# A change to a kernel

A Trainium2 kernel in Tile. Each change is traced through the code before it is run; then its result is given, and at the end why.

## The inputs

From the reference program:

~~~python
D_MODEL = 1024
BATCH = 1
SEQ = 1024
DEPTH = 1
DEC_BATCH = 8
DEC_SEQ = 1
PAST_LEN = 8192
PAGE_SIZE = 128
MIX_W = D_MODEL
POOL_W = MIX_W // 2
RWKV_W = MIX_W - POOL_W
POOL_WINDOWS = (2, 4, 8, 16)
N_POOL_GROUPS = len(POOL_WINDOWS)
POOL_GC = POOL_W // N_POOL_GROUPS
POOL_BUF = max(POOL_WINDOWS) - 1
HEAD_DIM = 64
N_HEADS = RWKV_W // HEAD_DIM
W_LORA = 64
A_LORA = 64
G_LORA = 128
SHIFT_W = 3 * RWKV_W + W_LORA + A_LORA + G_LORA
IN_W = POOL_W + SHIFT_W
D_FF = 4 * D_MODEL
RMS_EPS = 1e-6
GN_EPS = 64e-5
NORM_EPS = 1e-12
kernel_name = 'hymba_pool_rwkv7_decode_step'
_first_inputs = setup_inputs
_narrow_inputs = setup_inputs
~~~

The reference program's inputs, by name, type and shape:

~~~text
x_prompt: float32 [1, 1024, 1024]
x_sample: float32 [8, 1, 1024]
state_wkv: float32 [1, 8, 8, 64, 64]
state_shift: float32 [1, 8, 1, 1792]
state_pool: float32 [1, 8, 15, 512]
norm1_g: float32 [1, 1024]
w_in: float32 [1, 1024, 2304]
shift_mu: float32 [1, 1792]
pool_w: float32 [1, 4, 128, 128]
pool_scale: float32 [1, 512]
w0: float32 [1, 512]
w_lora_up: float32 [1, 64, 512]
a0: float32 [1, 512]
a_lora_up: float32 [1, 64, 512]
g_lora_up: float32 [1, 128, 512]
k_k: float32 [1, 512]
k_a: float32 [1, 512]
r_k: float32 [1, 8, 64]
ln_x_g: float32 [1, 512]
ln_x_b: float32 [1, 512]
w_out: float32 [1, 1024, 1024]
norm2_g: float32 [1, 1024]
w_up: float32 [1, 1024, 4096]
w_down: float32 [1, 4096, 1024]
norm_f_g: float32 [1024]
~~~

## The kernel

This version passes the check below.

~~~python
from contextlib import ExitStack
import numpy as np
import concourse.bass as bass
from concourse import mybir
F32 = mybir.dt.float32
F32R = mybir.dt.float32r
AF = mybir.ActivationFunctionType
ALU = mybir.AluOpType
AX = mybir.AxisListType
PSUM = bass.MemoryType.PSUM
DRAM = bass.MemoryType.DRAM
P = 128
D = 1024
NP = 1024
NDEC = 8
T = NP + NDEC
BLK = [(0, 512), (512, 260), (772, 260)]
SEG = [(0, 256), (256, 256), (512, 256), (768, 264)]
HALF = [(0, 512), (512, 520)]
KT = D // P
NJ = 14
BIG = 1.0e38
LEAD = 600
LEADX = 300
LEADS = 1000
LEADW = 0
LEADE = 200
LEADI = 500
LEADJ = 500
NMA = 4
NRKV = 2
NWR = 4
NWH = 6
NX = 2
QUEUE = 1
ORDER = """R0 S0 R1 S1 P00 I0 Q P01 C0 I1 P02 C1 R2 S2 R3 T S3 L I2 R4 C2 I3 R5 C3 S4 S5 I4 R6 C4 I5 R7 C5 S6 S7 I6 P10 C6 I7 P11 P12 D"""
NBV = 4
NSEG = 4
V_G1, V_MU, V_PS, V_A0, V_KK, V_KA, V_RK, V_LG, V_LB, V_G2, V_GF, V_W0 = 0, 8, 22, 26, 30, 34, 38, 42, 46, 50, 58, 66
NVEC = 70
C_ID, C_MS, C_BO, C_CJ, C_ON, C_D = 0, 128, 256, 384, 512, 640
C_RC = C_D + 520
NCONST = C_RC + 64
def shape_constants():
    c = np.zeros((P, NCONST), np.float32)
    p = np.arange(P)
    s = p % 64
    c[:, C_ID:C_ID + 128] = np.eye(P)
    t = np.arange(64)
    c[:, C_MS:C_MS + 64] = s[:, None] < t[None, :]
    c[:, C_MS + 64:C_MS + 128] = s[:, None] <= t[None, :]
    same = (p[:, None] // 64) == (p[None, :] // 64)
    c[:, C_BO:C_BO + 128] = same
    c[:, C_CJ:C_CJ + 128] = np.eye(P) - same / 64.0
    c[:, C_ON:C_ON + 128] = 1.0
    c[:, C_D:C_D + 520] = np.arange(520) % 65 > 0
    for g, w in enumerate((2, 4, 8, 16)):
        c[:, C_RC + 16 * g:C_RC + 16 * g + 16] = 1.0 / np.minimum(w, np.arange(16) + 1)
    return c
class Unit:
    def __init__(self, hp, half):
        self.hp, self.half = hp, half
        self.nm = f"{hp}_{half}"
class Block:
    def __init__(self, n):
        self.q, self.b = n // 2 % 2, n % 2 + 2 * (n // 4)
        self.nm = f"{self.q}_{self.b}"
        self.U, self.AR, self.RB, self.BKT = {}, {}, {}, {}
def build(nc, tc, I, O, dbg=None):
    with ExitStack() as ctx:
        _build(ctx, nc, tc, I, O, dbg or {})
def _build(ctx, nc, tc, I, O, dbg):
    V, A, PE, SY, GP = nc.vector, nc.scalar, nc.tensor, nc.sync, nc.gpsimd
    def f32(ap):
        return ap.bitcast(F32)
    def act(out, in_, func=AF.Copy, bias=0.0, scale=1.0, **k):
        A.activation(out, in_, func, bias=bias, scale=scale, **k)
    def open_pool(stack, name, bufs=1, **k):
        return stack.enter_context(tc.tile_pool(name=name, bufs=bufs, **k))
    R = (slice(0, 64), slice(64, 128))
    QM = (A, GP, SY)[QUEUE]
    A.preload_act_table_set("natural_log_exp_and_others")
    cp = open_pool(ctx, "const")
    wp = open_pool(ctx, "weights")
    ps_d = open_pool(ctx, "psd", 2, space=PSUM)
    ps_m = open_pool(ctx, "psm", 2, space=PSUM)
    dr = open_pool(ctx, "scratch", space=DRAM)
    mix_d = [[dr.tile([P, HALF[i][1]], F32, name=f"mix{k}_{i}") for i in range(2)] for k in range(KT)]
    cst = cp.tile([P, NCONST], F32, name="cst")
    vec = cp.tile([P, NVEC], F32, name="vec")
    SY.dma_start(vec, I["vecs"])
    ident = cst[:, C_ID:C_ID + 128]
    MS = cst[:, C_MS:C_MS + 128]
    BO = cst[:, C_BO:C_BO + 128]
    CJ = cst[:, C_CJ:C_CJ + 128]
    ON = cst[:, C_ON:C_ON + 128]
    DM = cst[:, C_D:C_D + 520]
    col = lambda base, i: vec[:, base + i:base + i + 1]
    sm = cp.tile([P, 4], F32, name="sm")
    for i, v in enumerate((1e-6, 1e-12, 64e-5, -0.5)):
        V.memset(sm[:, i:i + 1], v)
    EPS6, EPS12, EPSG, MHALF = (sm[:, i:i + 1] for i in range(4))
    ona = cp.tile([P, 26], F32, name="ona")
    omu, oka, na0, nw0 = ona[:, 0:14], ona[:, 14:18], ona[:, 18:22], ona[:, 22:26]
    V.tensor_scalar(omu, vec[:, V_MU:V_MU + 14], -1.0, 1.0, ALU.mult, ALU.add)
    V.tensor_scalar(oka, vec[:, V_KA:V_KA + 4], -1.0, 1.0, ALU.mult, ALU.add)
    V.tensor_scalar(nw0, vec[:, V_W0:V_W0 + 4], -1.0, None, ALU.mult)
    V.tensor_scalar(na0, vec[:, V_A0:V_A0 + 4], -1.0, None, ALU.mult)
    def rstd(out, ps, ms, tmp):
        act(ms, ps, AF.Identity, bias=EPS6, scale=1.0 / D)
        act(tmp, ms, AF.Ln)
        act(out, tmp, AF.Exp, scale=-0.5)
        V.tensor_tensor(tmp, out, out, op=ALU.mult)
        V.scalar_tensor_tensor(tmp, tmp, -0.5, ms, ALU.mult, ALU.mult)
        V.scalar_tensor_tensor(out, tmp, 1.5, out, ALU.add, ALU.mult)
    def sigm(out, in_, bias, scale, last_bias=0.0):
        act(out, in_, AF.Exp, bias=bias, scale=scale)
        V.tensor_scalar(out, out, BIG, None, ALU.min)
        act(out, out, AF.Ln, bias=1.0)
        act(out, out, AF.Exp, scale=-1.0, bias=last_bias)
    def weights(src, into=None):
        out = []
        n = int(np.prod(src.shape[1:]))
        for o in range(0, n, 512):
            w = min(512, n - o)
            raw = wp.tile([P, 512], F32, tag="wr", name="wr", bufs=NWR)
            if len(src.shape) > 2:
                GP.dma_start(raw.rearrange("p (m c) -> p m c", c=P), src)
            else:
                GP.dma_start(raw[:, :w], src[:, o:o + w])
            if into:
                h, l = into
            else:
                h = wp.tile([P, 512], F32R, tag="wh", name="wh", bufs=NWH)
                l = wp.tile([P, 512], F32R, tag="wl", name="wl", bufs=NWH)
            with tc.high_priority(offset=LEADW):
                act(h[:, :w], raw[:, :w])
                V.tensor_tensor(l[:, :w], raw[:, :w], f32(h[:, :w]), op=ALU.subtract)
            out += [(h[:, c:c + P], l[:, c:c + P]) for c in range(0, w, P)]
        return out
    def gemm(ps, w, ops):
        n = 3 * len(ops)
        i = 0
        for (h, l), (mh, ml) in zip(w, ops):
            for lhs, rhs in ((h, mh), (h, ml), (l, mh)):
                PE.matmul(ps, lhs, rhs, start=i == 0, stop=i == n - 1)
                i += 1
    st_left, st_x, st_s = ExitStack(), ExitStack(), ExitStack()
    zp = open_pool(st_left, "zp", reuse_waits="tile")
    rcp = open_pool(st_left, "rcp", reuse_waits="tile")
    ps_c = open_pool(st_left, "psc", 1, space=PSUM)
    pcs = ps_c.tile([P, 512], F32, name="pcs")
    ps_i = open_pool(st_left, "psi", 1, space=PSUM)
    ps_y = open_pool(st_left, "psy", 2, space=PSUM)
    s1 = open_pool(st_s, "s1", reuse_waits="tile")
    pp = open_pool(st_x, "pp", side="right", reuse_waits="tile")
    xp = open_pool(st_x, "xp", side="right", reuse_waits="tile")
    big = lambda nm, t="u0": pp.tile([P, 536], F32, tag="p" + t, name=nm)
    X = {}
    def token_block(b):
        c0, n = SEG[b]
        xh = xp.tile([P, KT, 264], F32R, tag="xh", name=f"xh{b}", bufs=NX)
        xl = xp.tile([P, KT, 264], F32R, tag="xl", name=f"xl{b}", bufs=NX)
        rs = xp.tile([P, 264], F32, tag="rs", name=f"rs{b}", bufs=NX)
        X[b] = (xh, xl, rs)
        acc = big(f"acc{b}", "f" if b % 2 else "e")[:, :512].rearrange("p (k t) -> p k t", k=2)
        raw = []
        def parts(k):
            if b == 0:
                xr = big(f"xr{b}_{k}", ("u0", "u1", "d0", "d1")[k // 2])
            elif b == 1:
                xr = s1.tile([P, 512 if k > 2 else 520], F32, tag=("w", "a", "t", "kk")[k // 2], name=f"xr{b}_{k}")
            else:
                xr = wp.tile([P, 512], F32, tag="wr", name=f"xr{b}_{k}", bufs=NWR)
            xr = xr[:, :512].rearrange("p (k t) -> p k t", k=2)
            raw.append(xr)
            SY.dma_start(xr, I["xT"][:, k:k + 2, c0:c0 + 256])
            for i in range(2):
                x, g, h = xr[:, i, :], col(V_G1, k + i), xh[:, k + i, :256]
                act(h, x, scale=g)
                V.scalar_tensor_tensor(xl[:, k + i, :256], x, g, f32(h), ALU.mult, ALU.subtract)
        def square(k):
            xr = raw[k // 2]
            if k:
                act(xr, xr, AF.Square)
                V.tensor_tensor(acc, acc, xr, op=ALU.add)
            else:
                act(acc, xr, AF.Square)
        for k in range(0, KT, 2):
            parts(k)
            if b > 1:
                square(k)
            if b == 0 and k == 2:
                yield
        yield
        if b < 2:
            for k in range(0, KT, 2):
                square(k)
        ss = (ps_i if b < 2 else ps_d).tile([P, 512], F32, tag="i" if b < 2 else "d", name=f"ss{b}")
        for i in range(2):
            PE.matmul(ss[:, :256], ON, acc[:, i, :], start=i == 0, stop=i == 1)
        if b == 3:
            xd, xg = (s1.tile([P, KT, NDEC], F32, tag=x, name=f"xd{x}") for x in ("t", "kk"))
            SY.dma_start(xd, I["xT"][:, :, NP:])
            V.tensor_tensor(xg, xd, vec[:, V_G1:V_G1 + 8].unsqueeze(2).to_broadcast([P, KT, NDEC]), op=ALU.mult)
            act(xh[:, :, 256:264], xg)
            V.tensor_tensor(xl[:, :, 256:264], xg, f32(xh[:, :, 256:264]), op=ALU.subtract)
            V.tensor_tensor(xg, xd, xd, op=ALU.mult)
            V.tensor_reduce(xd[:, 0, :], xg.rearrange("p k b -> p b k"), axis=AX.X, op=ALU.add)
            PE.matmul(ss[:, 256:264], ON, xd[:, 0, :], start=True, stop=True)
        ms, t = (s1.tile([P, 264], F32, tag="pr", name=f"{x}{b}", bufs=3) for x in ("ms", "tt"))
        with tc.high_priority(offset=LEADX if b > 1 else 0):
            rstd(rs[:, :n], ss[:, :n], ms[:, :n], t[:, :n])
        yield
    def project_block(m, w, b, use):
        n = SEG[b][1]
        first = m == 17 and b < 2
        ps = (ps_y if first else ps_d).tile([P, 512], F32, tag="y" if first else "d", name=f"pj{m}_{b}")
        gemm(ps[:, :n], w, [(X[b][0][:, k, :n], X[b][1][:, k, :n]) for k in range(KT)])
        with tc.high_priority(offset=LEADE):
            use(b, n, ps, X[b][2])
    ahead, late = {}, {}
    def project(m, half, use):
        w = ahead.pop(m, None) or weights(I["w_in"][m])
        for b in (2 * half, 2 * half + 1):
            if b in late:
                with tc.high_priority(offset=LEADX):
                    next(late.pop(b))
            project_block(m, w, b, use)
    tailU = zp.tile([P, 4, 23], F32, name="tailU")
    tailS = zp.tile([P, NJ, 9], F32, name="tailS")
    prevT = zp.tile([P, NJ, NDEC], F32, name="prevT")
    carry = zp.tile([P, NJ], F32, name="carry")
    def shifted(j, half, out):
        mu = col(V_MU, j)
        def use(b, n, ps, rs):
            l0 = 256 * (b % 2)
            pr = s1.tile([P, 264], F32, tag="pr", name=f"pr{j}_{b}", bufs=3)
            V.tensor_tensor(pr[:, :n], ps[:, :n], rs[:, :n], op=ALU.mult)
            act(out[:, l0:l0 + n], pr[:, :n], scale=omu[:, j:j + 1])
            d = out[:, l0 + 1:l0 + 256]
            V.scalar_tensor_tensor(d, pr[:, 0:255], mu, d, ALU.mult, ALU.add)
            if b:
                d = out[:, l0:l0 + 1]
                V.scalar_tensor_tensor(d, carry[:, j:j + 1], mu, d, ALU.mult, ALU.add)
            if b < 3:
                act(carry[:, j:j + 1], pr[:, 255:256])
            else:
                d = out[:, l0 + 256:l0 + 264]
                V.scalar_tensor_tensor(d, prevT[:, j, :], mu, d, ALU.mult, ALU.add)
                act(tailS[:, j, :], pr[:, 255:264])
        project(4 + j, half, use)
    wup, aup, lol = (zp.tile([P, 512], F32R, name=x) for x in ("wup", "aup", "lol"))
    glu = zp.tile([P, 512], F32, name="glu")
    Zt = {}
    def low_rank(half):
        n = HALF[half][1]
        z0 = big(f"z0{half}", "f")
        zw, za = (zp.tile([P, 520], F32R, tag=x, name=f"{x}{half}") for x in ("zw", "za"))
        z1 = zp.tile([P, 520], F32, tag="z1", name=f"z1{half}", bufs=2)
        shifted(12, half, z0)
        shifted(13, half, z1)
        sigm(z0[0:64, :n], z0[0:64, :n], 0.0, 2.0)
        V.tensor_scalar(z0[0:64, :n], z0[0:64, :n], -2.0, 1.0, ALU.mult, ALU.add)
        for z, r, q in ((zw, R[0], R[1]), (za, R[1], R[0])):
            act(z[r, :n], z0[r, :n])
            V.tensor_tensor(z[q, :n], z0[r, :n], f32(z[r, :n]), op=ALU.subtract)
        sigm(z1[:, :n], z1[:, :n], 0.0, -1.0)
        Zt[half] = (zw, za, z1)
    def lora_up(ps, w, hp, z, r, cs):
        hcol = slice(hp * P, (hp + 1) * P)
        PE.matmul(ps, w[:, hcol], z[:, cs], start=True, stop=False)
        PE.matmul(ps, lol[r, hcol], z[r, cs], start=False, stop=True)
    dvec = zp.tile([P, 4, 5, NDEC], F32, name="dvec")
    rocol = zp.tile([P, 4, NDEC], F32, name="rocol")
    def rkv(U):
        U.k, U.r, U.v = (s1.tile([P, 520], F32, tag=x, name=f"{x}{U.nm}", bufs=NRKV) for x in "krv")
        for t, base in ((U.k, 4), (U.r, 0), (U.v, 8)):
            shifted(base + U.hp, U.half, t)
    Sf = [zp.tile([P, 2, 64], F32, name=f"Sf{q}") for q in range(2)]
    blocks = [Block(n) for n in range(8)]
    def stage1(U):
        hp, nm = U.hp, U.nm
        zw, za, _ = Zt[U.half]
        r3 = lambda x: x.rearrange("p (c t) -> p c t", t=64)
        tmp = lambda x, w=512: s1.tile([P, w], F32, tag=x, name=f"{x}{nm}")
        psm = lambda x: ps_m.tile([P, 512], F32, tag="m", name=f"{x}{nm}")
        k, r, v = U.k[:, :512], U.r[:, :512], U.v[:, :512]
        if U.half:
            for q, src in ((2, U.k), (3, U.r), (4, U.v)):
                act(dvec[:, hp, q, :], src[:, 512:520])
        pw = psm("pw")
        lora_up(pw, wup, hp, zw, R[0], slice(0, 512))
        w, a = tmp("w", 520), tmp("a", 520)
        w3 = w.rearrange("p (c t) -> p c t", t=65)
        V.memset(w3[:, :, 0:1], 0.0)
        sigm(w3[:, :, 1:65], r3(pw), nw0[:, hp:hp + 1], -1.0, MHALF)
        V.tensor_tensor_scan(w, DM, w, 0.0, ALU.mult, ALU.add)
        pa = psm("pa")
        lora_up(pa, aup, hp, za, R[1], slice(0, 512))
        sigm(a[:, :512], pa, na0[:, hp:hp + 1], -1.0)
        t, kk = tmp("t"), tmp("kk")
        act(t, k, AF.Square, scale=col(V_KK, hp))
        pk = psm("pk")
        PE.matmul(pk, BO, t, start=True, stop=True)
        act(t, pk, AF.Ln, bias=EPS12)
        act(t, t, AF.Exp, scale=-0.5)
        V.scalar_tensor_tensor(kk, k, col(V_KK, hp), t, ALU.mult, ALU.mult)
        V.scalar_tensor_tensor(t, kk, -1.0, a[:, :512], ALU.mult, ALU.mult)
        act(a[:, :512], a[:, :512], AF.Identity, bias=oka[:, hp:hp + 1], scale=col(V_KA, hp))
        V.tensor_tensor(k, k, a[:, :512], op=ALU.mult)
        U.bv = rcp.tile([P, 512], F32, tag="bv", name=f"bv{nm}", bufs=NBV)
        V.scalar_tensor_tensor(U.bv, r, col(V_RK, hp), k, ALU.mult, ALU.mult)
        pb = psm("pb")
        PE.matmul(pb, BO, U.bv, start=True, stop=True)
        V.tensor_tensor(U.bv, pb, v, op=ALU.mult)
        act(a, w, AF.Exp)
        act(w, w, AF.Exp, scale=-1.0)
        Ep, Em = (x.rearrange("p (c t) -> p c t", t=65) for x in (w, a))
        for i in range(2):
            cc, ls = slice(4 * i, 4 * i + 4), slice(256 * i, 256 * i + 256)
            nm = f"{hp}_{2 * U.half + i}"
            u, pair = hp % 2, hp // 2 + 2 * U.half
            B = blocks[2 * pair + i]
            B.U[u] = U
            if u == 0:
                B.AA = rcp.tile([P, 8 * 64 + 16], F32, tag="AA", name=f"AA{B.nm}", bufs=2)
                GP.memset(B.AA[:, 512:], 0.0)
                B.gam = rcp.tile([P, 2, 4], F32, tag="gam", name=f"gam{B.nm}", bufs=4)
            act(B.gam[:, u], Ep[:, cc, 64])
            A3 = B.AA[:, 256 * u:256 * u + 256].rearrange("p (c t) -> p c t", t=64)
            seg = u + 2 * i if pair % 2 else 2 * u + i
            AR, RB, BKT = B.AR[u], B.RB[u], B.BKT[u] = ARs[seg], RBs[seg], BKTs[seg]
            for h in range(2):
                rr = R[h]
                V.tensor_tensor(AR[rr, :, 0, h, :], r3(kk[rr, ls]), Ep[rr, cc, 0:64], op=ALU.mult)
                V.tensor_tensor(AR[rr, :, 1, h, :], r3(U.r[rr, ls]), Ep[rr, cc, 1:65], op=ALU.mult)
                V.tensor_tensor(BK[rr, :, h, :], r3(t[rr, ls]), Em[rr, cc, 1:65], op=ALU.mult)
                V.tensor_tensor(BK[rr, :, 1 - h, :], r3(U.k[rr, ls]), Em[rr, cc, 1:65], op=ALU.mult)
            scs = [ps_m.tile([P, 4, 128], F32, tag="m", name=f"sc{nm}_{h}") for h in range(2)]
            for c in range(4):
                for h in range(2):
                    PE.matmul(scs[h][:, c, :], BK[R[h], c, :, :], AR[R[h], c, :, h, :], start=True, stop=True)
            for h in range(2):
                rr, ro = R[h], R[1 - h]
                psc = scs[h]
                act(A3[rr], psc[rr, :, 0:64])
                V.tensor_tensor(RB[:, :, h, :], psc[:, :, 64:128], MS[:, 64:128].unsqueeze(1).to_broadcast([P, 4, 64]),
                                op=ALU.mult)
                V.tensor_tensor(AR[ro, :, 0, h, :], psc[ro, :, 0:64], MS[ro, 0:64].unsqueeze(1).to_broadcast([64, 4, 64]),
                                op=ALU.mult)
            pt = ps_m.tile([P, 4, 128], F32, tag="m", name=f"bkt{nm}")
            for c in range(4):
                PE.transpose(pt[:, c, :], BK[:, c, :, :].rearrange("p a t -> p (a t)"), ident)
            act(BKT.rearrange("p c h t -> p c (h t)"), pt)
        if u:
            for i in range(2):
                token_rows(blocks[2 * pair + i])
    def token_rows(B):
        i = B.b % 2
        B.SV = rcp.tile([P, 4, 2, 2, 64], F32, tag="SV", name=f"SV{B.nm}", bufs=2)
        S2 = B.SV.rearrange("p (c e) u h t -> p c e u h t", e=2)
        pv = ps_m.tile([P, 2, 2, 128], F32, tag="m", name=f"vt{B.nm}")
        for u in range(2):
            for c in range(2):
                PE.transpose(pv[:, c, u, :], B.U[u].v[:, 256 * i + 128 * c:256 * i + 128 * c + 128], ident)
        for h in range(2):
            for e in range(2):
                act(S2[R[1 - h], :, e, :, h, :], pv[R[e], :, :, 64 * h:64 * h + 64])
    ARs = [rcp.tile([P, 4, 2, 2, 64], F32, name=f"AR{i}") for i in range(NSEG)]
    RBs = [rcp.tile([P, 4, 2, 64], F32, name=f"RB{i}") for i in range(NSEG)]
    BKTs = [rcp.tile([P, 4, 2, 64], F32, name=f"BKT{i}") for i in range(NSEG)]
    BK = rcp.tile([P, 4, 2, 64], F32, name="BK")
    for t in ARs:
        for h in range(2):
            GP.memset(t[R[1 - h], :, 1, h, :], 0.0)
    Xs = rcp.tile([64, 272], F32, name="Xs")
    Es = rcp.tile([64, 16, 48], F32, name="Es")
    TTs = [rcp.tile([P, 8, 2, 64], F32, name=f"TT{i}") for i in range(2)]
    blk_d = [dr.tile([32 * 2080], F32, name=f"blk{i}") for i in range(2)]
    inv_d = [dr.tile([8, 4, 32, 64], F32, name=f"inv{i}") for i in range(2)]
    parity = [0]
    def inverse_setup():
        V.memset(Xs, 0.0)
        for t in range(16):
            V.memset(Xs[:, 17 * t:17 * t + 1], 1.0)
        V.memset(Es, 0.0)
        for t in TTs:
            V.memset(t, 0.0)
        for d in inv_d:
            SY.dma_start(d[:, :, 16:32, 32:64].rearrange("c g i k -> (c g) i k"), Es[0:32, :, 0:32])
    def inverse(B):
        i2 = parity[0]
        parity[0] = 1 - i2
        blk, inv, TT = blk_d[i2], inv_d[i2], TTs[i2]
        AA = B.AA[:, 0:512].rearrange("p (c t) -> p c t", t=64)
        Dg = rcp.tile([64, 272], F32, tag="Dg", name=f"Dg{B.nm}")
        tm = rcp.tile([64, 512], F32, tag="tm", name=f"tm{B.nm}")
        tw = rcp.tile([64, 64], F32, tag="tw", name=f"tw{B.nm}")
        for h in range(2):
            SY.dma_start(blk.rearrange("(c h q) -> h q c", c=8, h=2)[h, 0:4096].rearrange("(r k) c -> r c k", k=64), AA[R[h]])
        for j in range(2):
            q = slice(16 * j, 16 * j + 16)
            SY.dma_start(Dg[32 * j:32 * j + 32, 0:256].rearrange("p (i k) -> p i k", k=16),
                         blk.rearrange("(b q) -> b q", q=2080)[:, 0:2048].rearrange("b (i k) -> b i k", k=64)[:, q, q])
        with tc.high_priority(offset=LEADI):
            m = 1
            while m < 16:
                nb = 8 // m
                def quarter(x, r, c):
                    o = 16 * m * r + m * c
                    x = x.rearrange("p (b q) -> p b q", b=nb)[:, :, o:o + 16 * m]
                    return x.rearrange("p b (i c) -> p b i c", c=16)[:, :, :, 0:m]
                L, X21 = quarter(Dg, 0, 1), quarter(Xs, 1, 0)
                if m == 1:
                    V.tensor_copy(X21, L)
                else:
                    W = tw[:, :8 * m].rearrange("p (b i j) -> p b i j", b=nb, i=m)
                    for l, r, out in ((L.rearrange("p b k i -> p b i k"), quarter(Xs, 0, 0), W),
                                      (quarter(Xs, 1, 1), W, X21)):
                        if m == 2:
                            pr = tm[:, :32].rearrange("p (k b i j) -> p k b i j", k=2, b=nb, i=2)
                            for k in range(2):
                                V.tensor_tensor(pr[:, k], l[:, :, :, k].unsqueeze(3).to_broadcast([64, nb, 2, 2]),
                                                r[:, :, k].unsqueeze(2).to_broadcast([64, nb, 2, 2]), op=ALU.mult)
                            V.tensor_tensor(out, pr[:, 0], pr[:, 1], op=ALU.add)
                            continue
                        pr = tm[:, :8 * m * m].rearrange("p (b i j k) -> p b i j k", b=nb, i=m, j=m)
                        for q in range(nb):
                            V.tensor_tensor(pr[:, q], l[:, q].unsqueeze(2).to_broadcast([64, m, m, m]),
                                            r[:, q].rearrange("p k j -> p j k").unsqueeze(1).to_broadcast([64, m, m, m]),
                                            op=ALU.mult)
                        V.tensor_reduce(out, pr, axis=AX.X, op=ALU.add)
                m *= 2
            X = Xs[:, 0:256].rearrange("p (t s) -> p t s", s=16)
            XT = X.rearrange("p t s -> p s t")
            act(Es[0:32, :, 0:16], XT[0:32])
            act(Es[32:64, :, 16:32], XT[32:64])
            act(Es[0:32, :, 32:48], X[0:32])
            act(Es[32:64, :, 32:48], XT[32:64])
            fl = lambda x: x.rearrange("c g i k -> (c g) i k")
            SY.dma_start(fl(inv[:, :, 0:16, 0:48]), Es[0:32])
            SY.dma_start(fl(inv[:, :, 16:32, 0:32]), Es[32:64, :, 0:32])
            SY.dma_start(fl(inv[:, :, 0:16, 48:64]), Es[32:64, :, 32:48])
            TX = rcp.tile([P, 8, 64], F32, tag="TX", name=f"TX{B.nm}")
            SY.dma_start(TX, inv.rearrange("c g r k -> (g r) c k"))
        with tc.high_priority(offset=LEADJ):
            pi = ps_i.tile([P, 512], F32, tag="i", name=f"pi{B.nm}")
            pz, pv = (pi[:, 128 * q:128 * q + 128].rearrange("p (c k) -> p c k", k=16) for q in range(2))
            p2 = pi[:, 256:512].rearrange("p (c k) -> p c k", k=32)
            for c in range(8):
                for g in range(4):
                    q = 64 * c + 32 * (g % 2) + 16
                    PE.matmul(pz[32 * g:32 * g + 32, c, :], B.AA[32 * g:32 * g + 16, q:q + 32],
                              TX[32 * g:32 * g + 16, c, 32:48], start=True, stop=True)
            Z = rcp.tile([P, 8, 16], F32, tag="Z", name=f"Z{B.nm}")
            act(Z, pz)
            for c in range(8):
                for g in range(4):
                    r = slice(32 * g, 32 * g + 16)
                    PE.matmul(pv[r, c, :], Z[r, c, :], TX[r, c, 48:64], start=True, stop=True)
            for g in range(4):
                r = slice(32 * g, 32 * g + 16)
                act(TX[r, :, 16:32], pv[r])
            XB = rcp.tile([P, 8, 32], F32, tag="Dg", name=f"XB{B.nm}")
            V.transpose(XB, TX[:, :, 0:32])
            Z2 = rcp.tile([P, 8, 32], F32, tag="tm", name=f"Z2{B.nm}")
            RQ = [(slice(64 * h, 64 * h + 32), slice(64 * h + 32, 64 * h + 64)) for h in range(2)]
            for c in range(8):
                for r, q in RQ:
                    PE.matmul(p2[q, c, :], AA[r, c, 32:64], XB[r, c, :], start=True, stop=True)
            for r, q in RQ:
                act(Z2[q], p2[q])
            for c in range(8):
                for r, q in RQ:
                    PE.matmul(p2[r, c, :], Z2[q, c, :], TX[q, c, 0:32], start=True, stop=True)
            for r, q in RQ:
                h = r.start // 64
                act(TT[r, :, h, 0:32], TX[r, :, 0:32])
                act(TT[q, :, h, 32:64], TX[q, :, 0:32])
                act(TT[r, :, h, 32:64], p2[r])
        B.TT = TT
    def chain(B):
        i, half = B.b % 2, B.b // 2
        SV, TT, Sq = B.SV, B.TT, Sf[B.q]
        for h in range(2):
            if B.b == 0:
                GP.memset(SV[R[h], 0, :, h, :], 0.0)
            else:
                act(SV[R[h], 0, :, h, :], Sq[R[h]])
        pyp = [ps_y.tile([P, 512], F32, tag="y", name=f"py{B.nm}_{u}") for u in range(2)]
        py = [x.rearrange("p (c h t) -> p c h t", h=2, t=64) for x in pyp]
        pq, pa = (pcs[:, o:o + 256].rearrange("p (u h t) -> p u h t", u=2, t=64) for o in (0, 256))
        pu = pa
        for c in range(4):
            gn = f"{B.nm}_{c}"
            gam = [B.gam[:, u, c:c + 1] for u in range(2)]
            sg = rcp.tile([P, 2, 2, 64], F32, tag="sg", name=f"sg{gn}", bufs=2)
            for u in range(2):
                PE.matmul(pq[:, u], B.AR[u][:, c, 0, :, :], SV[:, c, u], start=True, stop=True)
                PE.matmul(py[u][:, c, :, :], SV[:, c, u], B.AR[u][:, c, 1, :, :], start=True, stop=False)
            Q = rcp.tile([P, 2, 2, 64], F32, tag="Q", name=f"Q{gn}", bufs=1)
            act(Q, pq)
            for u in range(2):
                PE.matmul(pa[:, u], TT[:, 4 * u + c, :, :], Q[:, u], start=True, stop=True)
            for u in range(2):
                act(sg[:, u], SV[:, c, u], scale=gam[u])
            for h in range(2):
                act(SV[R[h], c, :, h, :], pa[R[h], :, h, :])
            for u in range(2):
                PE.matmul(pu[:, u], B.BKT[u][:, c, :, :], SV[:, c, u], start=True, stop=True)
            for u in range(2):
                PE.matmul(py[u][:, c, :, :], SV[:, c, u], B.RB[u][:, c, :, :], start=False, stop=True)
            for h in range(2):
                for u in range(2):
                    dst = Sq[R[h], u, :] if c == 3 else SV[R[h], c + 1, u, h, :]
                    V.scalar_tensor_tensor(dst, pu[R[h], u, h, :], gam[u][R[h]], sg[R[h], u, h, :], ALU.mult, ALU.add)
        ys, q = (rcp.tile([P, 2, 256], F32, tag=x, name=f"{x}{B.nm}") for x in ("ys", "q"))
        for u in range(2):
            for h in range(2):
                act(ys[R[h], u].rearrange("p (c t) -> p c t", t=64), py[u][R[h], :, h, :])
        fl = lambda x: x.rearrange("p u t -> p (u t)")
        pm, pv = pyp
        PE.matmul(pm, CJ, fl(ys), start=True, stop=True)
        act(fl(q), pm, AF.Square)
        PE.matmul(pv, BO, fl(q), start=True, stop=True)
        act(fl(q), pv, AF.Ln, bias=EPSG, scale=1.0 / 64)
        act(fl(q), fl(q), AF.Exp, scale=-0.5)
        V.tensor_tensor(fl(ys), pm, fl(q), op=ALU.mult)
        ts = slice(256 * i, 256 * i + 256)
        for u in range(2):
            hp = 2 * B.q + u
            PE.matmul(pm[:, 256 * u:256 * u + 256], glu[:, hp * P:(hp + 1) * P], Zt[half][2][:, ts], start=True, stop=True)
        for u in range(2):
            hp = 2 * B.q + u
            out = ys[:, u]
            V.scalar_tensor_tensor(out, out, col(V_LG, hp), B.U[u].bv[:, ts], ALU.mult, ALU.add)
            V.scalar_tensor_tensor(out, out, col(V_LB, hp), pm[:, 256 * u:256 * u + 256], ALU.add, ALU.mult)
            QM.dma_start(mix_d[4 + hp][half][:, ts], out)
            if B.b == 3:
                QM.dma_start(O["wkv_p"][hp], Sq[:, u, :])
    def decode(dp):
        zw, za, z1 = Zt[1]
        bc4 = lambda x: x.unsqueeze(2).to_broadcast([P, 4, 8])
        v4 = lambda base: bc4(vec[:, base:base + 4])
        bc = lambda x: x.unsqueeze(2).to_broadcast([P, 8, 64])
        da, dq, dk, dw, dy = (dp.tile([P, 4, 8], F32, tag=x, name=x) for x in ("da", "dq", "dk", "dw", "dy"))
        r2 = dp.tile([P, 4, 8, 2], F32, tag="r2", name="r2")
        i2 = dp.tile([P, 64], F32, tag="i2", name="i2")
        kk, b1, k, r, v = (dvec[:, :, q, :] for q in range(5))
        fl = lambda x: x.rearrange("p g b -> p (g b)")
        V.tensor_tensor(i2, ident[:, 0:64], ident[:, 64:128], op=ALU.add)
        V.memset(r2, 0.0)
        S = []
        for hp in range(4):
            S.append(dp.tile([P, 8, 64], F32, tag="S", name=f"dS{hp}", bufs=2))
            SY.dma_start(S[hp], I["state_wkvT"][:, hp])
        pt, pw = (ps_m.tile([P, 512], F32, tag="m", name=x) for x in ("pad", "pwd"))
        o4 = lambda c: pt[:, c:c + 32].rearrange("p (g b) -> p g b", b=8)
        for hp in range(4):
            lora_up(pt[:, 8 * hp:8 * hp + 8], aup, hp, za, R[1], slice(512, 520))
        for hp in range(4):
            lora_up(pw[:, 8 * hp:8 * hp + 8], wup, hp, zw, R[0], slice(512, 520))
        V.tensor_tensor(da, o4(0), v4(V_A0), op=ALU.add)
        sigm(da, da, 0.0, -1.0)
        V.tensor_tensor(dw, pw[:, 0:32].rearrange("p (g b) -> p g b", b=8), v4(V_W0), op=ALU.add)
        sigm(dw, dw, 0.0, -1.0, MHALF)
        act(dw, dw, AF.Exp, scale=-1.0)
        V.tensor_tensor(dk, k, v4(V_KK), op=ALU.mult)
        V.tensor_tensor(dq, dk, dk, op=ALU.mult)
        PE.matmul(pt[:, 64:96], BO, fl(dq), start=True, stop=True)
        act(dq, o4(64), AF.Ln, bias=EPS12)
        act(dq, dq, AF.Exp, scale=-0.5)
        V.tensor_tensor(kk, dk, dq, op=ALU.mult)
        V.tensor_tensor(b1, kk, da, op=ALU.mult)
        V.tensor_tensor(da, da, v4(V_KA), op=ALU.mult)
        V.tensor_tensor(da, da, bc4(oka), op=ALU.add)
        V.tensor_tensor(k, k, da, op=ALU.mult)
        V.tensor_tensor(dq, r, k, op=ALU.mult)
        V.tensor_tensor(dq, dq, v4(V_RK), op=ALU.mult)
        PE.matmul(pt[:, 128:160], BO, fl(dq), start=True, stop=True)
        V.tensor_tensor(rocol, o4(128), v, op=ALU.mult)
        for h in range(2):
            act(r2[R[h], :, :, h], r[R[h]])
        yield
        for hp in range(4):
            q5 = lambda q: dvec[:, hp, q, :]
            W, X2, T2 = (dp.tile([P, 8, 64], F32, tag=x, name=f"{x}{hp}") for x in ("dW", "dX", "dT"))
            pa, pv = (ps_m.tile([P, 512], F32, tag="m", name=f"{x}{hp}") for x in ("dpa", "dpv"))
            p3 = lambda x: x.rearrange("p (b v) -> p b v", v=64)
            f2 = lambda x: x.rearrange("p b v -> p (b v)")
            V.tensor_tensor(W, S[hp], bc(q5(0)), op=ALU.mult)
            PE.matmul(pa, BO, f2(W), start=True, stop=True)
            for b in range(8):
                act(X2[:, b, :], i2, scale=q5(4)[:, b:b + 1])
            PE.matmul(pv, BO, f2(X2), start=True, stop=True)
            for b in range(8):
                act(S[hp][:, b, :], S[hp][:, b, :], scale=dw[:, hp, b:b + 1])
            V.tensor_tensor(T2, p3(pa), bc(q5(1)), op=ALU.mult)
            V.tensor_tensor(S[hp], S[hp], T2, op=ALU.subtract)
            V.tensor_tensor(W, p3(pv), bc(q5(2)), op=ALU.mult)
            V.tensor_tensor(S[hp], S[hp], W, op=ALU.add)
            for b in range(8):
                PE.matmul(pa[0:64, 2 * b:2 * b + 2], S[hp][:, b, :], r2[:, hp, b, :], start=True, stop=True)
            for h in range(2):
                act(dy[R[h], hp, :], pa[0:64, 0:16].rearrange("p (b h) -> p b h", h=2)[:, :, h])
            SY.dma_start(O["wkv_s"][:, hp], S[hp])
            yield
        pt = ps_m.tile([P, 512], F32, tag="m", name="ydT")
        PE.matmul(pt[:, 64:96], CJ, fl(dy), start=True, stop=True)
        act(dq, o4(64), AF.Square)
        PE.matmul(pt[:, 128:160], BO, fl(dq), start=True, stop=True)
        for hp in range(4):
            PE.matmul(pt[:, 192 + 8 * hp:200 + 8 * hp], glu[:, hp * P:(hp + 1) * P], z1[:, 512:520],
                      start=True, stop=True)
        act(dq, o4(128), AF.Ln, bias=EPSG, scale=1.0 / 64)
        act(dq, dq, AF.Exp, scale=-0.5)
        V.tensor_tensor(da, o4(64), dq, op=ALU.mult)
        V.tensor_tensor(da, da, v4(V_LG), op=ALU.mult)
        V.tensor_tensor(da, da, rocol, op=ALU.add)
        V.tensor_tensor(da, da, v4(V_LB), op=ALU.add)
        V.tensor_tensor(da, da, o4(192), op=ALU.mult)
        for hp in range(4):
            SY.dma_start(mix_d[4 + hp][1][:, 512:520], da[:, hp, :])
    poold = zp.tile([P, 4, NDEC], F32, name="poold")
    ucar = zp.tile([P, 4, 16], F32, name="ucar")
    def pool_rows():
        sp = big("sp")
        SY.dma_start(sp[:, :480], I["state_poolT"])
        for g, win in enumerate((2, 4, 8, 16)):
            V.tensor_reduce(poold[:, g, :], sp[:, 120 * g:120 * g + 120].rearrange("p (b r) -> p b r", r=15)[:, :, 16 - win:15],
                            axis=AX.X, op=ALU.add)
        QM.dma_start(O["pool_s"], I["state_pool"][:, 1:15, :])
    def pool_group(g, half):
        win = 2 << g
        u, d = big(f"u{g}_{half}", f"u{g % 2}"), big(f"d{g}_{half}", f"d{g % 2}")
        e = d if g == 0 else big(f"e{g}_{half}", "e")
        if half:
            act(u[:, 0:16], ucar[:, g, :])
        else:
            GP.memset(u[:, 0:16], 0.0)
        def use(b, n, ps, rs):
            l0 = 16 + 256 * (b % 2)
            V.tensor_tensor(u[:, l0:l0 + n], ps[:, :n], rs[:, :n], op=ALU.mult)
        w = weights(I["w_in"][g])
        for i in range(2):
            project_block(g, w, 2 * half + i, use)
            yield
        n = HALF[half][1]
        pw_sb = pp.tile([P, P], F32, tag="pw", name=f"pw{g}_{half}")
        GP.dma_start(pw_sb, I["pool_w"][g])
        if half:
            act(tailU[:, g, :], u[:, 16 + 497:16 + 520])
        else:
            act(ucar[:, g, :], u[:, 512:528])
        src, w, i, o = u, 1, g % 2, 1
        while w < win:
            dst = (d, e)[i]
            V.tensor_tensor(dst[:, o:528], src[:, o:528], src[:, o - w:528 - w], op=ALU.add)
            src, w, i = dst, 2 * w, 1 - i
            o += w
        c = 16
        if half:
            V.tensor_tensor(poold[:, g, :], poold[:, g, :], u[:, 528:536], op=ALU.add)
            V.scalar_tensor_tensor(d[:, 528:536], poold[:, g, :], 1.0 / win, u[:, 528:536], ALU.mult, ALU.subtract)
        else:
            V.tensor_tensor(d[:, 16:32], d[:, 16:32], cst[:, C_RC + 16 * g:C_RC + 16 * g + 16], op=ALU.mult)
            V.tensor_tensor(d[:, 16:32], d[:, 16:32], u[:, 16:32], op=ALU.subtract)
            c = 32
        V.scalar_tensor_tensor(d[:, c:528], d[:, c:528], 1.0 / win, u[:, c:528], ALU.mult, ALU.subtract)
        yield
        for o, w in ((0, 256), (256, n - 256)):
            ps = ps_m.tile([P, 512], F32, tag="m", name=f"po{g}_{half}_{o}")
            PE.matmul(ps[:, :w], pw_sb, d[:, 16 + o:16 + o + w], start=True, stop=True)
            act(d[:, 16 + o:16 + o + w], ps[:, :w], scale=col(V_PS, g))
        QM.dma_start(mix_d[g][half], d[:, 16:16 + n])
    groups = {}
    def pools(half, part):
        if part == 0:
            groups[half] = [pool_group(g, half) for g in range(4)]
        for g in ((0, 1, 0, 1, 0, 1), (2, 3, 2, 3, 0, 1, 2, 3), (2, 3))[part]:
            next(groups[half][g], None)
    def tails():
        QM.dma_start(O["tailU"], tailU)
        QM.dma_start(O["tailS"], tailS)
    units = [Unit(n % 4, n // 4) for n in range(8)]
    starts = [token_block(b) for b in range(2)]
    ahead[16] = weights(I["w_in"][16, :, 0:512])
    next(starts[0])
    ahead[16] += weights(I["w_in"][16, :, 512:])
    for t in starts:
        next(t)
    ahead[17] = weights(I["w_in"][17])
    SY.dma_start(cst, I["consts"])
    for t in starts:
        next(t)
    SY.dma_start(prevT, I["state_shiftT"])
    for w, r, src in ((wup, R[0], "w_lora_up"), (aup, R[1], "a_lora_up")):
        raw = wp.tile([P, 512], F32, tag="wr", name=f"r{src}", bufs=NWR)
        for q in R:
            SY.dma_start(raw[q], I[src])
        act(w, raw)
        V.tensor_tensor(lol[r], raw[r], f32(w[r]), op=ALU.subtract)
    SY.dma_start(glu, I["g_lora_up"])
    inverse_setup()
    low_rank(0)
    def lead_chain(B):
        with tc.high_priority(offset=LEAD):
            chain(B)
    def later_tokens():
        with tc.high_priority(offset=LEADX):
            late.update((b, token_block(b)) for b in (2, 3))
            next(late[2])
            ahead[16] = weights(I["w_in"][16])
            next(late[3])
    st_d = ExitStack()
    dec = []
    def decode_start():
        st_s.close()
        dec.append(decode(open_pool(st_d, "dp", reuse_waits="tile")))
        next(dec[0])
    calls = {"R": (rkv, units), "S": (stage1, units), "I": (inverse, blocks), "C": (lead_chain, blocks)}
    for c in ORDER.split():
        if c[0] in calls:
            call, of = calls[c[0]]
            call(of[int(c[1])])
        elif c[0] == "P":
            pools(int(c[1]), int(c[2]))
        else:
            {"Q": pool_rows, "T": later_tokens, "L": lambda: low_rank(1), "D": decode_start}[c]()
    dec = dec[0]
    tails()
    st_x.close()
    x1 = []
    def open_x1(half):
        c0, n = HALF[half]
        xq = open_pool(ctx, f"x1{half}", side="right", reuse_waits="tile")
        x1.append(xq.tile([P, KT, n], F32, name=f"x1{half}"))
        for k in range(0, KT, 4):
            SY.dma_start(x1[half][:, k:k + 4, :], I["xT"][:, k:k + 4, c0:c0 + n])
    def x1s(m, c, n):
        h = int(c >= 512)
        return x1[h][:, m, c - 512 * h:c - 512 * h + n]
    def mixed(op, k, half, bufs):
        n = HALF[half][1]
        raw = op.tile([P, n], F32, tag="mr", name=f"mr{k}_{half}", bufs=bufs)
        h = op.tile([P, n], F32R, tag="mh", name=f"mh{k}_{half}", bufs=8)
        l = op.tile([P, n], F32R, tag="ml", name=f"ml{k}_{half}", bufs=8)
        SY.dma_start(raw, mix_d[k][half])
        act(h, raw)
        V.tensor_tensor(l, raw, f32(h), op=ALU.subtract)
        return h, l
    def out_block(m, w, ops, half, o, q):
        c = HALF[half][0] + o
        ps = ps_d.tile([P, 512], F32, tag="d", name=f"mx{half}_{m}_{o}_{len(ops)}")
        gemm(ps[:, :q], w, [(h[:, o:o + q], l[:, o:o + q]) for h, l in ops])
        d = x1s(m, c, q)
        V.tensor_tensor(d, ps[:, :q], d, op=ALU.add)
    lead_chain(blocks[7])
    open_x1(0)
    with tc.tile_pool(name="opa", bufs=1, side="right", reuse_waits="tile") as op:
        ops = [mixed(op, k, 0, NMA) for k in range(KT)]
        for m in range(KT):
            out_block(m, weights(I["w_out"][m]), ops, 0, 0, 512)
            next(dec, None)
    open_x1(1)
    for _ in dec:
        pass
    st_d.close()
    st_left.close()
    hq = open_pool(ctx, "h2", reuse_waits="tile")
    h2 = [hq.tile([P, KT, T], F32R, tag=f"h2{x}", name=f"h2{x}") for x in "hl"]
    rs2 = hq.tile([P, T], F32, name="rs2")
    def square_sum(ps, m, c, n, acc, sq):
        act(sq if m else acc, x1s(m, c, n), AF.Square)
        if m:
            V.tensor_tensor(acc, acc, sq, op=ALU.add)
        if m == KT - 1:
            PE.matmul(ps[:, :n], ON, acc, start=True, stop=True)
    def norm2(c, n, tmp):
        for m in range(KT):
            x, h, g = x1s(m, c, n), h2[0][:, m, c:c + n], col(V_G2, m)
            act(h, x, scale=g)
            V.scalar_tensor_tensor(h2[1][:, m, c:c + n], x, g, f32(h), ALU.mult, ALU.subtract)
        ss = ps_m.tile([P, 512], F32, tag="m", name=f"ss2{c}")
        acc = tmp(f"acc2{c}")[:, :n]
        for m in range(KT):
            square_sum(ss, m, c, n, acc, m and tmp(f"sq2_{c}_{m}")[:, :n])
        rstd(rs2[:, c:c + n], ss[:, :n], tmp(f"ms2{c}")[:, :n], tmp(f"tt2{c}")[:, :n])
    ups = {}
    def up(f, w, b):
        if f not in ups:
            ups[f] = [mp.tile([P, T], F32R, tag=f"u{x}", name=f"u{x}{f}", bufs=6) for x in "hl"]
        uh, ul = ups[f]
        c, n = BLK[b]
        cs = slice(c, c + n)
        ps = ps_u.tile([P, 512], F32, tag="u", name=f"up{f}_{c}")
        gemm(ps[:, :n], w, [(h2[0][:, k, cs], h2[1][:, k, cs]) for k in range(KT)])
        u = tmp(f"u{f}_{c}")[:, :n]
        V.scalar_tensor_tensor(u, ps[:, :n], 0.0, rs2[:, cs], ALU.max, ALU.mult)
        V.tensor_tensor(u, u, u, op=ALU.mult)
        act(uh[:, cs], u)
        V.tensor_tensor(ul[:, cs], u, f32(uh[:, cs]), op=ALU.subtract)
    ps_u = open_pool(ctx, "psu", 4, space=PSUM)
    with tc.tile_pool(name="opb", bufs=1, reuse_waits="tile") as op:
        ops = [mixed(op, k, 1, 3) for k in range(KT - 1)]
        for m in range(KT):
            w = weights(I["w_out"][m, :, :(KT - 1) * P])
            for o in (0, 260):
                out_block(m, w, ops, 1, o, 260)
        norm2(0, 512, lambda x: op.tile([P, 512], F32, tag="n2", name=x, bufs=2))
        last = [mixed(op, KT - 1, 1, 3)]
        w7 = [w for m in (0, 4) for w in weights(I["w_out"][m:m + 4, :, (KT - 1) * P:].rearrange("m p c -> p m c"))]
        for m in range(KT):
            for o in (0, 260):
                out_block(m, w7[m:m + 1], last, 1, o, 260)
    mp = open_pool(ctx, "mlp", reuse_waits="tile")
    tmp = lambda x, t="u": mp.tile([P, 512], F32, tag=t, name=x, bufs=3 if t == "u" else 1)
    w = weights(I["w_up"][0])
    up(0, w, 0)
    for c, n in BLK[1:]:
        norm2(c, n, tmp)
    for b in (1, 2):
        up(0, w, b)
    def ups_of(f):
        w = weights(I["w_up"][f])
        for b in range(3):
            up(f, w, b)
    def down(g, m, b, w):
        c, n = BLK[b]
        ps = ps_d.tile([P, 512], F32, tag="d", name=f"dn{g}_{m}_{b}")
        gemm(ps[:, :n], w, [(ups[4 * g + j][0][:, c:c + n], ups[4 * g + j][1][:, c:c + n]) for j in range(4)])
        d = x1s(m, c, n)
        V.tensor_tensor(d, ps[:, :n], d, op=ALU.add)
    for f in range(1, 4):
        ups_of(f)
    for g in range(7):
        ups_of(4 * g + 4)
        for m in range(KT):
            w = weights(I["w_down"][g, m])
            for b in range(3):
                down(g, m, b, w)
        for f in range(4 * g + 5, 4 * g + 8):
            ups_of(f)
    w7 = [hq.tile([P, 8, 512], F32R, tag=f"h2{x}", name=f"w7{x}") for x in "hl"]
    ws = [weights(I["w_down"][7, m], None if m < 4 else [x[:, m, :] for x in w7]) for m in range(KT)]
    pending = []
    def final(b, m, rs):
        c, n = BLK[b]
        h = int(b > 0)
        d = x1s(m, c, n)
        V.scalar_tensor_tensor(d, d, col(V_GF, m), rs, ALU.mult, ALU.mult)
        k = 2 if b == 2 else 4
        if m % k == k - 1:
            o = c - 512 * h
            (A if m == 3 else SY).dma_start(O["yT"][:, m + 1 - k:m + 1, c:c + n], x1[h][:, m + 1 - k:m + 1, o:o + n])
    for b, (c, n) in enumerate(BLK):
        ss = ps_u.tile([P, 512], F32, tag="u", name=f"ss3{b}")
        acc = tmp(f"acc3{c}", "acc")[:, :n]
        for m in range(KT):
            down(7, m, b, ws[m])
            d = x1s(m, c, n)
            sq = tmp(f"sq3_{b}_{m}")[:, :n] if m else acc
            act(sq, d, AF.Square)
            if 0 < m < KT - 1:
                V.tensor_tensor(acc, acc, sq, op=ALU.add)
            if m > KT - 3:
                PE.matmul(ss[:, :n], ON, acc if m < KT - 1 else sq, start=m < KT - 1, stop=m == KT - 1)
            if pending and (b == 2 or m > 2):
                final(*pending.pop(0))
        if b == 2:
            for q in pending:
                final(*q)
            pending = []
        rs = mp.tile([P, 512], F32, tag="rs3", name=f"rs3{b}", bufs=2)[:, :n]
        rstd(rs, ss[:, :n], tmp(f"ms3{b}")[:, :n], tmp(f"tt3{b}")[:, :n])
        pending += [(b, m, rs) for m in range(KT)]
    for q in pending:
        final(*q)
OUTS = {
    "yT": (P, KT, T), "wkv_p": (4, P, 64), "tailS": (P, NJ, 9), "tailU": (P, 4, 23),
    "wkv_s": (P, 4, 8, 64), "pool_s": (8, 14, 512),
}
def layout(inp):
    g = lambda n: np.asarray(inp[n])
    cols = lambda n: g(n).reshape(-1, P).T
    tiles = lambda w: w.reshape(w.shape[0] // P, P, -1, P).transpose(2, 1, 0, 3)
    A = {}
    x = np.concatenate([g("x_prompt")[0], g("x_sample")[:, 0]])
    A["xT"] = x.T.reshape(KT, P, T).transpose(1, 0, 2)
    A["consts"] = shape_constants()
    A["vecs"] = np.concatenate([cols(n) for n in ("norm1_g", "shift_mu", "pool_scale", "a0", "k_k", "k_a", "r_k",
                                                  "ln_x_g", "ln_x_b", "norm2_g", "norm_f_g", "w0")], axis=1)
    A["w_in"] = tiles(g("w_in")[0]).reshape(18, P, D)
    A["w_out"] = tiles(g("w_out")[0]).reshape(8, P, D)
    A["w_up"] = tiles(g("w_up")[0]).reshape(32, P, D)
    A["w_down"] = g("w_down")[0].reshape(8, 4, P, 8, P).transpose(0, 3, 2, 1, 4).reshape(8, 8, P, 512)
    A["state_shiftT"] = g("state_shift")[0, :, 0].reshape(NDEC, NJ, P).transpose(2, 1, 0)
    A["state_pool"] = g("state_pool")[0]
    A["state_poolT"] = A["state_pool"].reshape(120, 4, P).transpose(2, 1, 0).reshape(P, 480)
    A["state_wkvT"] = g("state_wkv")[0].reshape(NDEC, 4, 2, 64, 64).transpose(2, 4, 1, 0, 3).reshape(P, 4, NDEC, 64)
    A["w_lora_up"] = g("w_lora_up")[0]
    A["a_lora_up"] = g("a_lora_up")[0]
    A["g_lora_up"] = g("g_lora_up")[0]
    A["pool_w"] = g("pool_w")[0]
    return {k: np.ascontiguousarray(v) for k, v in A.items()}
def program(A, dbg=()):
    import concourse.bacc as bacc
    import concourse.tile as tile
    nc = bacc.Bacc("TRN2", target_bir_lowering=False, num_devices=1)
    I = {n: nc.dram_tensor(f"in_{n}", a.shape, F32, kind="ExternalInput").ap() for n, a in A.items()}
    O = {n: nc.dram_tensor(f"out_{n}", s, F32, kind="ExternalOutput").ap() for n, s in OUTS.items()}
    G = {n: nc.dram_tensor(f"dbg_{n}", s, F32, kind="ExternalOutput").ap() for n, s in dbg}
    with tile.TileContext(nc) as tc:
        build(nc, tc, I, O, G)
    return nc
def kernel(**inputs):
    from concourse.bass_utils import run_bass_kernel_spmd as run
    A = layout(inputs)
    nc = program(A)
    r = run(nc, [{f"in_{n}": a for n, a in A.items()}], core_ids=[0]).results[0]
    return outputs({n: r[f"out_{n}"] for n in OUTS})
def outputs(o):
    y = o["yT"].transpose(2, 1, 0).reshape(T, D)
    rows = lambda t: t.transpose(2, 1, 0).reshape(t.shape[2], -1)
    shift, pool = rows(o["tailS"]), rows(o["tailU"])
    return (
        y[:NP].reshape(1, NP, D), y[NP:].reshape(NDEC, 1, D),
        o["wkv_p"].reshape(1, 1, 8, 64, 64).transpose(0, 1, 2, 4, 3),
        shift[0].reshape(1, 1, 1, NJ * P), pool[:15].reshape(1, 1, 15, 512),
        o["wkv_s"].reshape(2, 64, 4, NDEC, 64).transpose(3, 2, 0, 4, 1).reshape(1, NDEC, 8, 64, 64), shift[1:].reshape(1, 8, 1, NJ * P),
        np.concatenate([o["pool_s"], pool[15:, None]], axis=1)[None],
    )
~~~

## The check

Each version is built for the chip and then run in the instruction-level simulator with its race detector on. The run must end, and the outputs must be finite and agree with the reference within bounds. A version can fail by a data race, a semaphore race, a deadlock, NaN or inf, wrong values, a read of memory that it has not written, or a refusal by the build. The simulator fills memory that was never written with NaN and refuses most reads of bytes that still belong to an earlier tile. Tile gives a tile its slot at its first write; tiles of one tag take their slots in the order in which the code first writes them, while other ready work may be reordered; a deadlock over slots is found when the kernel is built.

## Change 1, to the kernel above

~~~diff
--- before.py
+++ after.py
@@ -209,7 +209,7 @@
             V.tensor_reduce(xd[:, 0, :], xg.rearrange("p k b -> p b k"), axis=AX.X, op=ALU.add)
             PE.matmul(ss[:, 256:264], ON, xd[:, 0, :], start=True, stop=True)
         ms, t = (s1.tile([P, 264], F32, tag="pr", name=f"{x}{b}", bufs=3) for x in ("ms", "tt"))
-        with tc.high_priority(offset=LEADX if b > 1 else 0):
+        with tc.high_priority(offset=LEADX if b == 2 else 0):
             rstd(rs[:, :n], ss[:, :n], ms[:, :n], t[:, :n])
         yield
     def project_block(m, w, b, use):
@@ -220,7 +220,20 @@
         with tc.high_priority(offset=LEADE):
             use(b, n, ps, X[b][2])
     ahead, late = {}, {}
+    def project_later():
+        ws = [ahead.pop(m) for m in (16, 17)]
+        for b in (2, 3):
+            if b == 3:
+                with tc.high_priority(offset=LEADX):
+                    next(late[3])
+            next(late.pop(b))
+            for w, (m, use) in zip(ws, hold):
+                project_block(m, w, b, use)
+    hold = []
     def project(m, half, use):
+        if m > 15 and half:
+            hold.append((m, use))
+            return
         w = ahead.pop(m, None) or weights(I["w_in"][m])
         for b in (2 * half, 2 * half + 1):
             if b in late:
@@ -260,6 +273,8 @@
         z1 = zp.tile([P, 520], F32, tag="z1", name=f"z1{half}", bufs=2)
         shifted(12, half, z0)
         shifted(13, half, z1)
+        if half:
+            project_later()
         sigm(z0[0:64, :n], z0[0:64, :n], 0.0, 2.0)
         V.tensor_scalar(z0[0:64, :n], z0[0:64, :n], -2.0, 1.0, ALU.mult, ALU.add)
         for z, r, q in ((zw, R[0], R[1]), (za, R[1], R[0])):
@@ -712,7 +727,7 @@
             late.update((b, token_block(b)) for b in (2, 3))
             next(late[2])
             ahead[16] = weights(I["w_in"][16])
-            next(late[3])
+            ahead[17] = weights(I["w_in"][17])
     st_d = ExitStack()
     dec = []
     def decode_start():
@@ -733,9 +748,11 @@
     st_x.close()
     x1 = []
     def open_x1(half):
-        c0, n = HALF[half]
+        n = HALF[half][1]
         xq = open_pool(ctx, f"x1{half}", side="right", reuse_waits="tile")
         x1.append(xq.tile([P, KT, n], F32, name=f"x1{half}"))
+    def load_x1(half):
+        c0, n = HALF[half]
         for k in range(0, KT, 4):
             SY.dma_start(x1[half][:, k:k + 4, :], I["xT"][:, k:k + 4, c0:c0 + n])
     def x1s(m, c, n):
@@ -760,6 +777,7 @@
     open_x1(0)
     with tc.tile_pool(name="opa", bufs=1, side="right", reuse_waits="tile") as op:
         ops = [mixed(op, k, 0, NMA) for k in range(KT)]
+        load_x1(0)
         for m in range(KT):
             out_block(m, weights(I["w_out"][m]), ops, 0, 0, 512)
             next(dec, None)
@@ -804,6 +822,7 @@
     ps_u = open_pool(ctx, "psu", 4, space=PSUM)
     with tc.tile_pool(name="opb", bufs=1, reuse_waits="tile") as op:
         ops = [mixed(op, k, 1, 3) for k in range(KT - 1)]
+        load_x1(1)
         for m in range(KT):
             w = weights(I["w_out"][m, :, :(KT - 1) * P])
             for o in (0, 260):
~~~

### Trace

1. The diff, hunk by hunk.
 - `token_block`: the offset of `rstd` becomes LEADX only for b == 2. It touches `rs`, `ms` and `tt` (tag "pr", 3 slots).
 - `project`: calls with m > 15 and half 1 are stored in `hold`. `project_later` runs them block by block, with `ahead[16]` and `ahead[17]`. It touches `late[2]`, `late[3]`, PSUM tag "d" and tags "wh"/"wl".
 - `low_rank`: `project_later()` comes after both `shifted` calls when half is 1. It touches `z0` (tag "pf") and `z1`.
 - `later_tokens`: `next(late[3])` is replaced by loading `ahead[17]`. It touches "wr", "wh" and "wl".
 - `open_x1` / `load_x1`: the pool opening and the DMA are split. `load_x1(0)` and `load_x1(1)` follow the `mixed` lists. They touch `x1[0]`, `x1[1]` and the SY queue.

2. Names and call order. In ORDER, `R3 T S3 L` places T before L, with only `S3` between. T creates both generators, advances late[2] once, and fills `ahead[16]` and `ahead[17]`. L calls `low_rank(1)`. `shifted(12, 1, z0)` calls `project(16, 1, use)`, which appends (16, use). `shifted(13, 1, z1)` appends (17, use). Each `use` is a closure over its own `j`, `mu` and `out`, so late binding does no harm. `hold` is assigned before any call and has two entries when it is zipped with `ws`. `project(16, 0)` and `project(17, 0)` in `low_rank(0)` have half 0 and run as before. The names resolve.

3. Is the generator advanced often enough? For b = 2, T does the first `next` (four `parts`, each with `square(k)`, then the second `yield` statement), and `next(late.pop(2))` does ss2 and `rstd`. For b = 3, `next(late[3])` does the parts and `next(late.pop(3))` does ss3 and `rstd`. `X[b]` is set at the start of the first advance, so `X[3]` exists before `project_block(16, w, 3, use)`. The arithmetic order per column is unchanged. For `carry`, block 2 of j = 12 writes `carry[:, 12]` and block 3 of j = 12 reads it later in program order, and likewise for j = 13.

4. Weight slots. Each `weights(I["w_in"][m])` takes two 512-wide tiles, so 16 and 17 hold 4 of the 6 "wh" slots and 4 of the 6 "wl" slots. `S3` asks for no weights, and `project_later` asks for none, so nothing needs a seventh. On "wr" (4 slots) the first writes go: four xr2, two for 16, two for 17, four xr3. Each of the first eight is released by its own `act` and V operations, none of which depends on block 3. "wr" is not the trouble up to xr3.

5. X slots. `xh` has NX = 2, so X[2] takes the place of X[0] and X[3] that of X[1]. The last gemm that reads X[1] is in `R3` or in pool groups 0 to 3 of half 0, and all of these come before T. The slot is free when block 3 begins.

6. The scratch tiles of `pp`. `big = lambda nm, t="u0": pp.tile([P, 536], F32, tag="p" + t, name=nm)` and `pp` is opened with bufs=1, so each tag has one slot. In `token_block`, `acc = big(f"acc{b}", "f" if b % 2 else "e")`, so acc2 is tag "pe" and acc3 is tag "pf". In `low_rank`, `z0 = big(f"z0{half}", "f")`, so z01 is also tag "pf". Which of acc3 and z01 is written first?
 - Before the change, T ran `next(late[3])`. `act(acc, xr, AF.Square)` wrote acc3 at T, and z01 followed in L. acc3 is last read by the ss3 matmuls, which need nothing from z01. z01's writes merely waited for them.
 - After the change, `project_later` with b = 2 runs `next(late.pop(2))` and then `project_block(16, ws[0], 2, use)`. That `use` executes `act(out[:, l0:l0 + n], pr[:, :n], scale=...)` with out = z01, l0 = 0 and n = 256. This is z01's first write, and it takes the only "pf" slot, released by z00 of `low_rank(0)`.
 - Only then, at b = 3, does `next(late[3])` reach `square(0)` and `act(acc, xr, AF.Square)`, the first write of acc3. It needs the "pf" slot that z01 holds.

7. Can z01 give the slot back before acc3 is written? Its remaining accesses include these.
 - `project_block(16, w, 3, use)` writes z01[:, 256:520]: `act(out[:, 256:520], pr[:, :264])`, with pr from `V.tensor_tensor(pr, ps, rs)`, where rs is `X[3][2]`.
 - After `project_later`, `sigm(z0[0:64, :n], ...)` and `act(z[r, :n], z0[r, :n])` with n = 520 read those columns.
 A release depends on all accessors of the tile, so z01 is released after the last of them. `X[3][2]` is written by `rstd(rs[:, :n], ss[:, :n], ...)` of block 3. `ss` comes from `PE.matmul(ss[:, :256], ON, acc[:, i, :], ...)`, which reads acc3.

8. The circle is therefore: acc3's first write waits for z01's release. That release waits for the readers and writers of z01's second half. Those wait for rs3, rs3 for ss3, and ss3 for acc3. Could priority open it? `next(late[3])` stands under `tc.high_priority(offset=LEADX)`, but tiles of one tag are first written in the order of the code, and z01 comes first there. If z01 were to wait instead, the order rule would still keep acc3 behind it. No schedule avoids the circle. The one slot is also not enlarged by any `bufs` argument, because `big` passes none.

9. Does the even block suffer the same way? acc2 is tag "pe" and is written at T. Its previous users are pool tiles e1 to e3 of half 0, finished in `P02`, before T. Its last readers are the ss2 matmuls, which do not depend on block 3. Block 2 proceeds, so the stop comes at block 3.

10. PSUM tag "d" has two slots. The new order is ss2, pj16_2, pj17_2, ss3, pj16_3, pj17_3. pj16_2 is released once its multiply into "pr" has read it, and that multiply needs only rs2. ss3 would find a slot, so "d" adds no circle of its own. "pr" with 3 slots likewise: ms2, tt2, pr12_2, pr13_2, ms3, tt3. Each of the first four is drained by work on block 2.

11. The x1 hunks. `x1.append(...)` precedes `load_x1(0)`, and the DMA is issued before the `out_block` loop, whose V operation reads and writes `x1s(m, c, q)`. Tile tracks that read after the write. `load_x1(1)` comes before the `out_block(m, w, ops, 1, ...)` calls that first read x1[1]. `norm2(0, 512, ...)` reads x1[0] only. `n = HALF[half][1]` gives the same shapes, 512 and 520. The moved loads are written before their first read, and space is unchanged.

12. Weighing. The reordered gemms, the weight slots and the x1 loads hold up. The fault is that z01 and acc3 share the single slot of tag "pf", now in the order z01 then acc3, while z01 cannot be finished without acc3. It is certain on every schedule and is met while slots are assigned, before any value is computed. The forecast is a deadlock over slots, reported when the kernel is built.

Verdict before the run: it deadlocks (chance of passing: 3 in 100).

### Result

The version deadlocked.

~~~text
DeadlockException: Deadlock detected!
Tile u2_1_5849 (needed by I-5852, InstActivation from kernel.py::77) is waiting for a slot of tag 'pu0' of pool 'pp' (bufs=1); all of that tag's slots are held by u0_1_5444.
Tile pw1_1_5586 (needed by I-5587, InstDMACopy from kernel.py::666) is waiting for a slot of tag 'pw' of pool 'pp' (bufs=1); all of that tag's slots are held by pw0_1_5579.
Tile u3_1_5891 (needed by I-5894, InstActivation from kernel.py::77) is waiting for a slot of tag 'pu1' of pool 'pp' (bufs=1); all of that tag's slots are held by u1_1_5485.
Tile wr_3057 (needed by I-3058, InstDMACopy from kernel.py::130) is waiting for a slot of tag 'wr' (without tag= or offset=, a tile's tag is its name) of pool 'weights' (bufs=4); all of that tag's slots are held by xr3_0_2779, xr3_2_2786, xr3_4_2794, xr3_6_2802.
Tile acc3_2778 (needed by I-2785, InstActivation from kernel.py::77) is waiting for a slot of tag 'pf' of pool 'pp' (bufs=1); all of that tag's slots are held by z01_2698.
Tile w1_1_3986 (needed by I-3988, InstMemset from kernel.py::311) is waiting for a slot of tag 'w' of pool 's1' (bufs=1); all of that tag's slots are held by w0_1_3879.
Tile AA1_2_5108 (needed by I-5109, InstMemset from kernel.py::343) is waiting for a slot of tag 'AA' of pool 'rcp' (bufs=2); all of that tag's slots are held by AA0_2_3912, AA0_3_3946.
If the tiles on a line above must be live at the same time, raise bufs= for their tag or give some of them another tag.
  line 939, in kernel: nc = program(A)
  line 933, in program: with tile.TileContext(nc) as tc:
~~~

## Trying a fix

Steps 6 to 8 found this fault: acc3_2778 waits for tag 'pf' of pool 'pp' (bufs=1), held by z01_2698, whose second half needs acc3. A repair can give acc3 a slot independent of z01; tag "pe" is idle once the ss2 matmuls have read acc2.

~~~diff
--- before.py
+++ after.py
@@ -164,5 +164,5 @@
         rs = xp.tile([P, 264], F32, tag="rs", name=f"rs{b}", bufs=NX)
         X[b] = (xh, xl, rs)
-        acc = big(f"acc{b}", "f" if b % 2 else "e")[:, :512].rearrange("p (k t) -> p k t", k=2)
+        acc = big(f"acc{b}", "f" if b == 1 else "e")[:, :512].rearrange("p (k t) -> p k t", k=2)
         raw = []
         def parts(k):
~~~

acc3 now follows acc2 in "pe", and acc2 is released by the ss2 matmuls without block 3. The pool tiles e1 to e3 of half 0 end before T, and those of half 1 start after L, so no user comes between. Space is unchanged. The four xr3 tiles then drain and free "wr", which releases the later lines. The remaining risk is a fault hidden behind this one, such as the moved x1 loads; the counts give none. Chance of passing: 90 in 100.

The patched version passed the check.

The pass confirms that separating `acc3` from `z01` opens the circle, and that no second slot fault lay behind it. The patch cures the fault for the check and keeps every hunk of the change; the patched version was not run on a chip, and the moved x1 loads were never run alone. It gives up one freedom: `acc3`'s first write now waits for the `ss2` matmuls. A separate tag for `acc3` would avoid that wait, for more space.

## Why change 1 failed

The deciding rule, from the check's text, is that tiles of one tag are first written in code order. With one slot, the tile written first must therefore be finishable without the tile written second. The passing kernel kept to this because `later_tokens` advanced `late[3]` before `low_rank(1)` wrote `z01`: the accumulator came first and was freed by matmuls that need nothing from `z01`.

On a chip. The build stops while the instructions are being ordered, so no program exists and nothing reaches a chip.

The trace in hindsight. Steps 6 to 8 decided it, and the message confirms them. Step 9 is false in "finished in `P02`": the e tiles are last used in the third advance of each pool group, which `P00` makes for group 1 and `P01` for groups 2 and 3, while `P02` only works on the d tiles. Its conclusion that they are free before T stands, and the fix relies on it. Step 4 checked `wr` only "up to xr3" and left out that the xr3 tiles stay held behind `acc3`, which the message's `wr` line shows. The patched version settles the open doubts about the held gemms, the weight slots, PSUM tag "d" and the moved x1 loads as far as the simulator sees them, since it keeps them all.

To carry over. When a change moves a generator's advance past another tile's first write, list the tiles the generator allocates by tag, and check for each tag that a tile which must wait for a slot does not wait for tiles that cannot be finished without it. With one slot, the tile now written first must be finishable without the tile now written second.
